# A trunk of feed-forward, Mamba and RWKV stages with split-precision matmuls

A Trainium2 kernel in Tile, and a series of changes to it. Each change is traced through the code, then its result is given.

Six stages run in the order of `plan`, each taking its input, with an RMS normalisation, from the eight `h` tiles and adding its result to their contents. `Stream` brings weight slabs from DRAM through the `raw` tag over SP; ScalarE and a subtraction split each one into `whi` and `wlo`, and `mm3` forms three products per matmul into PSUM. In `Ffn`, slabs `2 * self.OWN` to `2 * KF - 1` are not split by the stream: `operands` reads them as `gate` and `up`, forms block sums in two `sums` tiles and splits those for the seven products per unit in `units`. `out_phase` multiplies by the output slabs, normalises, and starts the next stage, while `store` splits sixteen RWKV slabs early and parks them in DRAM. Tile generates the semaphores and assigns the slots, and `manual_schedule` blocks keep the written order on the engines they name.

## The inputs

The reference program's inputs, by name, type and shape:

~~~text
x: float32 [1, 512, 1024]
norms: float32 [2, 6, 1024]
ffn_w_in: float32 [2, 2, 1024, 5632]
ffn_w_out: float32 [2, 2, 2816, 1024]
m_in_proj: float32 [1, 1024, 6176]
m_conv_w: float32 [1, 4, 4096]
m_conv_b: float32 [1, 4096]
m_dt_bias: float32 [1, 32]
m_A_log: float32 [1, 32]
m_D: float32 [1, 32]
m_norm_w: float32 [1, 2048]
m_out_proj: float32 [1, 2048, 1024]
r_mix: float32 [1, 6, 1024]
r_w_rkv: float32 [1, 3, 1024, 1024]
r_w_o: float32 [1, 1024, 1024]
r_w0: float32 [1, 1024]
r_w1: float32 [1, 1024, 64]
r_w2: float32 [1, 64, 1024]
r_a0: float32 [1, 1024]
r_a1: float32 [1, 1024, 64]
r_a2: float32 [1, 64, 1024]
r_v0: float32 [0, 1024]
r_v1: float32 [0, 1024, 32]
r_v2: float32 [0, 32, 1024]
r_g1: float32 [1, 1024, 128]
r_g2: float32 [1, 128, 1024]
r_k_k: float32 [1, 1024]
r_k_a: float32 [1, 1024]
r_r_k: float32 [1, 16, 64]
r_lnx_w: float32 [1, 1024]
r_lnx_b: float32 [1, 1024]
~~~

## The kernel

This version passes the check below. Parts that the changes do not touch are left out, as marked.

~~~python
from contextlib import ExitStack
from itertools import chain
import numpy as np
import concourse.bass as bass
import concourse.bacc as bacc
import concourse.tile as tile
from concourse import mybir
from concourse.bass_utils import run_bass_kernel_spmd
F32 = mybir.dt.float32
F32R = mybir.dt.float32r
I32 = mybir.dt.int32
AF = mybir.ActivationFunctionType
ALU = mybir.AluOpType
ORDERED = {mybir.EngineType.Activation, mybir.EngineType.DVE, mybir.EngineType.Pool}
PSUM = bass.MemoryType.PSUM
DRAM = bass.MemoryType.DRAM
P = 128
T = 512
HT = 256
HALF = (slice(0, 256), slice(256, 512))
SLAB = 1024
D = 1024
KD = D // P
DFF = 2816
KF = DFF // P
EPS = 1e-6
MG = 8
MH = 32
MEPS = 1e-5
V_NORM = 0
V_CW = 96
V_CB = V_CW + 128
V_D = V_CB + 32
V_NW = V_D + 16
V_DT = V_NW + 16
V_AL = V_DT + 1
V_MIX = V_AL + 32
V_W0 = V_MIX + 48
V_A0 = V_W0 + 8
V_KK = V_A0 + 8
V_KA = V_KK + 8
V_RK = V_KA + 8
V_LW = V_RK + 8
V_LB = V_LW + 8
V_END = V_LB + 8
C_ID, C_ONE, C_TRI = 0, 128, 256
C_END = 384
R_SCAN, R_AB, R_G, R_BO, R_CM, R_SEL, R_SPR = 0, 512, 640, 1024, 1152, 1280, 1536
R_END = 2560
NP = 8
SQ = 8
S0 = "ttxxx"
S1 = "xxt"
SEQ = "s00ezN1x11NN10x110nxN00n0111222tt22NNx02x"
FIRST = "KlGlVltioHHtGGKziiGzK"
UNIT = "aagagahakkgaahtgkazvtaaoza"
UNIT_F = "afkkaghakgafgfhfafgfaavoafzttaaza"
DECAY = float(np.exp(-0.5))
REPS = 64e-5
def step(g, n=1):
    for _ in range(n):
        next(g, None)
class Stream:
    def __init__(self, nc, raw, split, dram, aps, stored, own, ahead=6, split_ahead=4):
        self.nc, self.raw, self.split, self.aps, self.own = nc, raw, split, aps, own
        self.kept = {i: [dram.tile([P, SLAB], F32, tag=f"{z}{i}", name=f"{z}_d") for z in ("khi", "klo")]
                     for i in range(stored[0], stored[0] + stored[1])}
        self.loaded, self.parts = [], []
        self.pos = 0
        self.lo_eng = nc.vector
        self.ahead, self.split_ahead = ahead, split_ahead
        self.limit = len(aps)
        self.hold = False
    def load(self, upto):
        while len(self.loaded) < min(upto + 1, self.limit):
            i = len(self.loaded)
            self.loaded.append(None if i in self.kept else self._raw(i))
    def _raw(self, i):
        ap = self.aps[i]
        n = ap.shape[-1]
        t = self.raw.tile([P, SLAB], F32, tag="raw", name=f"raw{i}")
        self.nc.sync.dma_start(t[:, :n], ap)
        return t, n
    def places(self, i=""):
        return [self.split.tile([P, SLAB], F32R, tag=z, name=f"{z}{i}") for z in ("whi", "wlo")]
    def _parts(self, i, t, n, eng):
        hi, lo = self.places(i)
        self.nc.scalar.copy(hi[:, :n], t[:, :n])
        eng.tensor_tensor(out=lo[:, :n], in0=t[:, :n], in1=hi[:, :n].bitcast(F32), op=ALU.subtract)
        return hi, lo
    def _split(self, upto):
        while len(self.parts) < min(upto + 1, self.limit):
            i = len(self.parts)
            if i in self.own:
                self.parts.append(None)
# ... lines 96 to 104 left out
    def raws(self, i):
        self.load(i + 1)
        return [t for t, _ in self.loaded[i:i + 2]]
    def store(self, first, n):
        made = None
        for i in list(self.kept)[first:first + n]:
            t = self._raw(i)
            if made:
                self._send(*made)
            made = i, self._parts(i, *t, self.nc.vector)
            yield
        self._send(*made)
        yield
    def _send(self, i, parts):
        for z, d in zip(parts, self.kept[i]):
            self.nc.sync.dma_start(d, z.bitcast(F32))
    def pause_after(self, n):
        self.limit = self.pos + n
    def resume(self):
        self.limit = len(self.aps)
        self.load(self.pos + 3)
    def prefetch(self, i=None):
        i = self.pos - 1 if i is None else i
        self.load(i if self.hold else i + self.ahead)
        self._split(i if self.hold else i + self.split_ahead)
    def load_ahead(self, n):
        self.load(self.pos - 1 + n)
    def parts_ahead(self, n):
        self._split(self.pos - 1 + n)
    def get(self):
        i = self.pos
        self.pos += 1
        self.prefetch(i)
        return self.parts[i]
class Stage:
    TAIL = 4
    def __init__(self, t, gi, scale):
        self.t, self.nc, self.gi, self.scale, self.rows = t, t.nc, gi, scale, []
    def slabs(self):
        raise NotImplementedError
    def own(self):
        return ()
# ... lines 147 to 158 left out
    def factors(self):
        return self.t.vec[:, self.gi * 8:self.gi * 8 + 8]
    def ready(self, hf):
        self.sqs.append(self.t.squares(hf, SQ, None if hf else self.nc.gpsimd))
        self.rows.append(self.rms_rows(hf))
    def early(self, hf):
        return iter(())
    def rms_rows(self, hf):
        t = self.t
        t.row_sums(self.sqs[hf], 2)
        r = t.row_rstd(2, 1.0 / D, EPS, keep=self.keep(hf))
        yield
        self.spread(self.rs[:, HALF[hf]], t.row_spread(r, 2))
        yield
    def keep(self, hf):
        return None
    def spread(self, out, rows):
        self.nc.scalar.copy(out, rows)
    def head(self, hf):
        raise NotImplementedError
    def start(self):
        for hf in range(2):
            for k in range(KD):
                self.pre_x(hf, k)
            self.ready(hf)
            for _ in self.head(hf):
                pass
    def add(self, hf, k, z):
        h = self.t.h[k][:, HALF[hf]]
        self.t.tt(h, h, z, ALU.add, self.nc.gpsimd if k % 2 else self.nc.vector)
    def body(self, nxt):
        raise NotImplementedError
class Trunk:
    def __init__(self, ctx, tc, ins, out, plan=("ffn0", "mamba", "ffn1", "ffn2", "rwkv", "ffn3")):
        nc = self.nc = tc.nc
        self.tc, self.ins = tc, ins
        self.const = ctx.enter_context(tc.tile_pool(name="const", bufs=1))
        self.small = ctx.enter_context(tc.tile_pool(name="small", bufs=4))
        self.ps = ctx.enter_context(tc.tile_pool(name="ps", bufs=8, space=PSUM))
        self.dram = ctx.enter_context(tc.tile_pool(name="dram", bufs=1, space=DRAM))
        raw = ctx.enter_context(tc.tile_pool(name="raw", bufs=4))
        split = ctx.enter_context(tc.tile_pool(name="split", bufs=8))
        self.slots = ctx.enter_context(tc.tile_pool(name="slots", bufs=54))
        make = {"ffn": Ffn, "mam": Mamba, "rwk": Rwkv}
        gis = {"ffn0": 0, "mamba": 2, "ffn1": 4, "ffn2": 6, "rwkv": 8, "ffn3": 10}
        stages = [make[p[:3]](self, gis[p], 0.5 if p[0] == "f" else 1.0) for p in plan]
        slabs = [s.slabs() for s in stages]
        base = [sum(map(len, slabs[:i])) for i in range(len(plan))]
        own = set()
        for b, s in zip(base, stages):
            s.base = b
            own |= {b + i for i in s.own()}
        self.stream = Stream(nc, raw, split, self.dram, [ap for z in slabs for ap in z],
                             (base[plan.index("rwkv")] + 9, 16), own)
        self.h = [self.slot("h") for _ in range(KD)]
        x = ins["x"].rearrange("p (k t) -> p k t", k=KD)
        self.vec = self.const.tile([P, V_END], F32, tag="vec", name="vec")
        self.cst = self.const.tile([P, C_END], F32, tag="cst", name="cst")
        nc.scalar.dma_start(self.vec[:, :V_CW], ins["vec"][:, :V_CW])
        for hf in range(2):
            self.stream.load_ahead(hf + 1)
# ... lines 220 to 226 left out
        self.tri = self.cst[:, C_TRI:C_TRI + P]
        self.fill = iter(())
        self.new_rs()
        first = stages[0]
        first.start()
        for i, st in enumerate(stages):
            st.body(stages[i + 1] if i + 1 < len(stages) else Output(self, out))
    def slot(self, name, dtype=F32):
        return self.slots.tile([P, T], dtype, tag="s", name=name)
    def bank(self, name):
        return self.ps.tile([P, T], F32, tag="ps", name=name)
    def mm(self, out, lhsT, rhs, start, stop=True):
        self.nc.tensor.matmul(out, lhsT, rhs, start=start, stop=stop, skip_group_check=True)
    def mm3(self, out, w, x, start, stop):
        self.mm(out, w[0], x[0], start, False)
        self.mm(out, w[0], x[1], False, False)
        self.mm(out, w[1], x[0], False, stop)
    def parts(self, t):
        hh, hl = self.slot("hh", F32R), self.slot("hl", F32R)
# ... lines 246 to 248 left out
    def tt(self, out, a, b, op, eng=None):
        (eng or self.nc.vector).tensor_tensor(out=out, in0=a, in1=b, op=op)
    def stt(self, out, a, s, b, op0, op1):
        self.nc.vector.scalar_tensor_tensor(out=out, in0=a, scalar=s, in1=b, op0=op0, op1=op1)
    def rsqrt(self, y, x):
        for _ in self.rsqrt_steps(y, x):
            step(self.fill)
    def rsqrt_steps(self, y, x):
        nc = self.nc
        p, n = x.shape
        t, g = (self.slot(nm)[:p, :n] if n > 32 else self.small.tile([P, 32], F32, tag=nm, name=nm)[:p, :n]
# ... lines 260 to 264 left out
        self.stt(g, t, 1.50227, g, ALU.add, ALU.mult)
        yield
        self.tt(t, g, g, ALU.mult)
        self.stt(t, t, 64.0 / 9.0, x, ALU.mult, ALU.mult)
        yield
        self.stt(t, t, -10.0 / 3.0, t, ALU.add, ALU.mult)
        self.stt(y, t, 5.0, g, ALU.add, ALU.mult)
        yield
    def new_rs(self):
        self.rs_bank = self.bank("rs_bank")
    def row_sums(self, ssq, nb, acc=None):
        acc = self.rs_bank if acc is None else acc
        for b in range(nb):
            for j, s in enumerate(ssq):
                self.mm(acc[:, b:b + 1], s[:, b * P:(b + 1) * P], self.ones[:, 0:1],
                        start=(b == 0 and j == 0), stop=(j == len(ssq) - 1))
    def row_rstd(self, nb, mean, eps, acc=None, keep=None):
        acc = self.rs_bank if acc is None else acc
        ms = self.small.tile([P, 4], F32, tag="ms", name="ms")[:, :nb] if keep is None else keep
        if isinstance(eps, float):
            self.nc.vector.tensor_scalar(out=ms, in0=acc[:, :nb], scalar1=mean, scalar2=eps, op0=ALU.mult, op1=ALU.add)
        else:
            self.stt(ms, acc[:, :nb], mean, eps, ALU.mult, ALU.add)
        r = self.small.tile([P, 4], F32, tag="rr", name="rr")[:, :nb]
        self.rsqrt(r, ms)
        return r
    def row_spread(self, r, nb, rb=None):
        rb = self.rs_bank[:, HT:] if rb is None else rb
        for b in range(nb):
            self.mm(rb[:, b * P:(b + 1) * P], r[:, b:b + 1].broadcast_to([P, P]), self.ident, start=(b == 0))
        return rb
    def squares(self, hf, step, eng=None):
        res = []
        for k in range(KD):
            s2, h = self.slot("sq")[:, :HT], self.h[k][:, HALF[hf]]
            if k % 2 and not eng:
                self.tt(s2, h, h, ALU.mult)
            else:
                self.nc.scalar.square(s2, h)
            if k % step:
                self.tt(res[-1], res[-1], s2, ALU.add, eng or (self.nc.vector if hf else self.nc.gpsimd))
            else:
                res.append(s2)
        return res
    def out_phase(self, get, nk, gi, scale, nxt, side=None, wide=False, eps=None, more=iter(())):
        nc = self.nc
        mps = range(2) if wide else range(4)
        tail = nk if side and not wide else 0 if wide else nxt.TAIL
        deep = tail == 8 < nk
        whole = wide or not (side or deep)
        place, pairs, banks = {}, {}, []
        def by_tile(ms):
            for m in ms:
                b = self.bank(f"acc{m}")
                banks.append(b)
                for hf in range(2):
                    place[hf, m] = b[:, HALF[hf]]
        def by_half(hf, mps):
            for mp in mps:
                b = pairs[hf, mp] = self.bank(f"acc{hf}{mp}")
                for j in range(2):
                    place[hf, 2 * mp + j] = b[:, HALF[j]]
        if whole:
            by_tile(range(2 * len(mps)))
        else:
            for hf in range(1 if side else 2):
                by_half(hf, mps)
        one_half = bool(side) and not wide
        side = side or iter(())
        def cols(m, k):
            c = (k % 2 * 4 + m % 4 if wide else m) * P
            return slice(c, c + P)
        def mm(hf, m, k, w, x):
            c = cols(m, k)
            self.mm3(place[hf, m], [a[:, c] for a in w], [a[:, HALF[hf]] for a in x],
                     k == 0 and (hf, m // 2) in pairs and m % 2 == 0, k == nk - 1)
        def mm_all(m, k, w, x):
            c = cols(m, k)
            self.mm3(banks[m], [a[:, c] for a in w], x, k == 0, k == nk - 1)
        slab = lambda k: self.stream.get() if k % 2 == 0 or not wide else ws[-1]
        ws, xs = [], []
        order = ExitStack()
        if wide:
            order.enter_context(self.tc.manual_schedule(engines=ORDERED))
        for k in range(nk):
            if deep and k == nk - tail:
                self.stream.pause_after(tail)
            if not deep or k < nk - tail:
                ws.append(slab(k))
            xs.append(get(k))
            if k < nk - tail:
                for m in range(2 * len(mps)):
                    if whole:
                        mm_all(m, k, ws[-1], xs[-1])
                    else:
                        for hf in range(2):
                            mm(hf, m, k, ws[-1], xs[-1])
                step(side)
                if k % 2:
                    step(more)
            elif one_half:
                for m in range(KD):
                    mm(0, m, k, ws[-1], xs[-1])
                    step(side)
        for _ in side:
            pass
        order.close()
        def products(hf, ms):
            for m in ms:
                for k in range(nk - tail, nk):
                    mm(hf, m, k, ws[k], xs[k])
        def across(hf, mps, ks=range(0 if wide else nk - tail, nk)):
            for k in ks:
                if k == len(ws):
                    ws.append(slab(k))
                for mp in mps:
                    for m in (2 * mp, 2 * mp + 1):
                        mm(hf, m, k, ws[k], xs[k])
        tg, sqs = [[], []], [None, None]
        def square(sq, hf, m):
            nc.scalar.square(sq[:, HALF[m % 2]], place[hf, m])
        def squared(hf, mp, sq=None):
            if sq is None:
                sq = self.slot("sq")
                if (hf, mp) in pairs:
# ... lines 390 to 399 left out
        def scaled(hf, mp):
            for m in (2 * mp, 2 * mp + 1):
                scale_tile(hf, m)
        def scale_tile(hf, m):
            if m % 2 == 0:
                tg[hf].append(self.slot("tg"))
            g = self.vec[:, gi * 8 + m:gi * 8 + m + 1]
            nc.vector.tensor_scalar(out=tg[hf][m // 2][:, HALF[m % 2]], in0=place[hf, m], scalar1=g, scalar2=None,
                                    op0=ALU.mult)
        def evac(hf, mp):
            squared(hf, mp)
            scaled(hf, mp)
        last = isinstance(nxt, Output)
        def norm(hf):
            self.row_sums([sqs[hf]], 2)
            r = self.row_rstd(2, 1.0 / D / scale ** 2, eps[hf] if eps else EPS / scale ** 2)
            yield
            rb = self.row_spread(r, 2)
            def times(mp):
                v = tg[hf][mp].rearrange("p (j t) -> p j t", j=2)
                self.tt(v, v, rb.unsqueeze(1).broadcast_to([P, 2, HT]), ALU.mult)
# ... lines 421 to 424 left out
            for mp in range(4):
                for k in (2 * mp, 2 * mp + 1):
                    nxt.add(hf, k, tg[hf][mp][:, HALF[k % 2]])
                if mp < 3 - last:
                    times(mp + 1 + last)
                for k in (2 * mp, 2 * mp + 1):
                    nxt.pre_x(hf, k)
                yield
            yield from nxt.early(hf)
        def run(ops):
            for i in ops:
# ... lines 436 to 439 left out
                elif i in "012":
                    nxt.pair(int(i))
                elif i in "st":
                    self.stream.lo_eng = nc.vector if i == "s" else nc.gpsimd
                    self.stream.parts_ahead(len(self.stream.parts) - self.stream.pos + 1)
                    self.stream.lo_eng = nc.vector
                else:
                    if i == "N":
                        self.fill = xa
                    step({"x": xa, "y": xb, "q": pb}.get(i, nb))
                    self.fill = iter(())
        with self.tc.manual_schedule(engines=ORDERED):
            if wide:
                for mp in mps:
                    for hf in range(2):
# ... lines 455 to 457 left out
                ws[:] = []
                self.stream.pause_after(nk // 2)
                across(0, (2, 3))
                evac(0, 2)
# ... lines 462 to 464 left out
                for i in range(4):
                    across(1, (2,), range(i * nk // 4, (i + 1) * nk // 4))
                    step(na, (1, 1, 2, 2)[i])
                evac(1, 2)
# ... lines 469 to 472 left out
            else:
                if one_half:
                    by_half(1, mps)
                for mp in range(4):
                    if deep and mp % 2 == 0:
                        across(0, (mp, mp + 1))
                    elif tail < min(nk, 8):
                        products(0, (2 * mp, 2 * mp + 1))
                    evac(0, mp)
# ... lines 482 to 496 left out
                for mp in range(4):
                    if deep:
                        for i in range(2):
                            ks = nk - tail + 4 * i
                            across(1, (mp,), range(ks, ks + 4))
                            if mp == 3 and i == 0:
                                run(S1)
                            step(na, (1, 6, 0, 0, 1, 0, 0, 0)[2 * mp + i])
                        if mp < 3:
# ... lines 506 to 524 left out
            else:
# ... lines 526 to 538 left out
                nxt.ready(1)
                hb = nxt.head(1)
                step(hb, 5)
                step(rows)
                for _ in hb:
                    pass
            if not deep:
                self.stream.hold = False
                self.stream.prefetch()
    def proj(self, outs, x, t0, n, m=P, step=P, first=True, side=None):
        for k in range(KD):
            for o, w, c in outs:
                self.mm3(o, [a[:, c + k * step: c + k * step + m] for a in w], [a[:, t0:t0 + n] for a in x[k]],
                         first and k == 0, k == KD - 1)
            if side and k in (3, 7):
                next(side, None)
class Output(Stage):
    def __init__(self, t, out):
        self.t, self.nc, self.rows = t, t.nc, []
        self.o = out.rearrange("p (k t) -> p k t", k=KD)
    def add(self, hf, k, z):
        self.t.tt(z, z, self.t.h[k][:, HALF[hf]], ALU.add, self.nc.gpsimd if k % 2 else self.nc.vector)
        (self.nc.scalar if hf and k % 2 == 0 else self.nc.sync).dma_start(self.o[:, k, HALF[hf]], z)
    def pre_x(self, hf, k):
        pass
    def ready(self, hf):
        pass
    def head(self, hf):
        return iter(())
class Ffn(Stage):
    HEAD = 2
    OWN = 5
    KEPT = (0, 1, KF - 2, KF - 1)
    def slabs(self):
        f = {0: 0, 4: 1, 6: 2, 10: 3}[self.gi]
        return [self.t.ins["win"][f, j] for j in range(2 * KF)] + [self.t.ins["wout"][f, j] for j in range(KF)]
    def own(self):
        return range(2 * self.OWN, 2 * KF)
    def factors(self):
        t = self.t
        g = t.small.tile([P, KD], F32, tag="gamma", name="gamma", bufs=2)
        self.nc.vector.tensor_scalar(out=g, in0=t.vec[:, self.gi * 8:self.gi * 8 + 8], scalar1=-1.0, scalar2=None,
                                     op0=ALU.mult)
        self.eps = []
        return g
    def keep(self, hf):
        self.eps.append(self.t.small.tile([P, 2], F32, tag="eps", name="eps"))
        return self.eps[hf]
    def spread(self, out, rows):
        self.nc.scalar.mul(out, rows, -1.0)
    def head(self, hf):
        t = self.t
        if hf == 0:
            self.hw = [t.stream.get() for _ in range(2 * self.HEAD)]
            self.hb, self.hid = [], {}
        banks = [t.bank("head") for _ in range(self.HEAD)]
        self.hb.append(banks)
        for k in range(KD):
            for j in range(self.HEAD):
                for i in range(2):
                    ms = slice(k * P, (k + 1) * P)
                    t.mm3(banks[j][:, HALF[i]], [a[:, ms] for a in self.hw[2 * j + i]],
                          [a[:, HALF[hf]] for a in self.x[k]], k == 0 and i == 0, k == KD - 1)
            yield
    def start(self):
# ... lines 604 to 606 left out
        def tile(hf, m):
            for k in range(KD):
                t.mm3(self.hb[hf][m // 2][:, HALF[m % 2]], [a[:, k * P:(k + 1) * P] for a in self.hw[m]],
                      [a[:, HALF[hf]] for a in self.x[k]], k == 0 and m % 2 == 0, k == KD - 1)
        for hf in range(2):
            for k in range(KD):
                self.pre_x(hf, k)
                if hf == 0 and k in (1, 7):
                    self.hw.append(t.stream.get())
            for m in range(2):
                tile(hf, m)
        for m in range(2, 2 * self.HEAD):
            self.hw.append(t.stream.get())
            for hf in range(2):
                tile(hf, m)
        self.ready(0)
        self.ready(1)
        t.stream.hold = False
        t.stream.prefetch()
    def gate(self, j, sl, n, gu):
        t = self.t
        g = t.slot("g")[:, :n]
        if j not in self.hid:
            self.hid[j] = t.slot("hid")
        t.tt(g, gu[0], self.rs[:, sl], ALU.mult)
        self.nc.scalar.activation(g, g, AF.Silu)
        t.stt(self.hid[j][:, sl], gu[1], -1.0, g, ALU.mult, ALU.mult)
    def park(self, j):
        if j not in self.KEPT:
            self.nc.sync.dma_start(self.hid_d[j], self.hid.pop(j))
    def fetch(self, j):
        if j < KF and j not in self.hid:
            self.hid[j] = self.t.slot("hid")
            self.nc.sync.dma_start(self.hid[j], self.hid_d[j])
    def sums(self, k):
        t, nc = self.t, self.nc
        f = []
        for q in (k, k + 4):
            f.append(t.slot("xf"))
            nc.scalar.mul(f[-1], t.h[q], self.gamma[:, q:q + 1])
        (y11, y12), (y21, y22) = ([z[:, sl] for sl in HALF] for z in f)
        ts = [t.slot("tf") for _ in range(2)]
        (t1, t2), (t3, t4) = ([z[:, sl] for sl in HALF] for z in ts)
        t.tt(t1, y11, y12, ALU.subtract)
        t.tt(t3, y22, y12, ALU.subtract)
        t.stt(t2, y22, -1.0, t1, ALU.mult, ALU.subtract)
        t.stt(t4, y21, -1.0, t2, ALU.mult, ALU.subtract)
        for z in ts:
            self.tsum.append(t.parts(z))
    def body(self, nxt):
        t, nc = self.t, self.nc
        self.hid_d = t.dram.tile([KF, P, T], F32, tag=f"hid{self.gi}", name="hid_d")
        self.tsum, self.w = [], {}
        def gates(hf):
            for j in range(self.HEAD):
                b = self.hb[hf][j]
                self.gate(j, HALF[hf], HT, [b[:, HALF[0]], b[:, HALF[1]]])
        def between():
            step(self.rows[1])
            yield
            gates(0)
            yield
            yield
            step(self.rows[1])
            gates(1)
        for _ in self.rows[0]:
            pass
        side = between()
        prep = None
        order = ExitStack()
        order.enter_context(t.tc.manual_schedule(engines=ORDERED | {mybir.EngineType.SP}))
        t.stream.limit = self.base + 2 * self.OWN + 2
        for j in range(self.HEAD, self.OWN):
            gu = []
            for i in range(2):
                gu.append(t.bank("gu"))
                t.proj([(gu[i], t.stream.get(), 0)], self.x, 0, T, side=side)
            for k in {self.HEAD: (0,), self.HEAD + 1: (1, 2), self.HEAD + 2: (3,)}.get(j, ()):
                self.sums(k)
            if j == self.OWN - 1:
                t.stream.limit = len(t.stream.aps)
                prep = self.operands(j + 1)
                step(prep, 3)
            self.gate(j, slice(0, T), T, gu)
            self.park(j)
        order.close()
        with t.tc.manual_schedule(engines=ORDERED | {mybir.EngineType.PE, mybir.EngineType.SP}):
            self.units(prep)
        t.out_phase(self.get, KF, self.gi + 1, self.scale, nxt, eps=self.eps_out(), more=self.store())
    def store(self):
        first, n = {0: (0, 6), 4: (6, 5), 6: (11, 5)}.get(self.gi, (0, 0))
        return self.t.stream.store(first, n) if n else iter(())
    def eps_out(self):
        for e in self.eps:
            self.nc.vector.tensor_scalar(out=e, in0=e, scalar1=EPS / self.scale ** 2, scalar2=None, op0=ALU.mult)
        return self.eps
    def get(self, k):
        self.fetch(k + 4)
        return self.first[k] if k < len(self.first) else self.t.parts(self.hid.pop(k))
    def operands(self, j):
        t, nc = self.t, self.nc
        gate, up = t.stream.raws(self.base + 2 * j)
        a11, a12, a21, a22 = gate[:, :T], gate[:, T:], up[:, :T], up[:, T:]
        sums = [t.stream.raw.tile([P, SLAB], F32, tag="sums", name="sums", bufs=2) for _ in range(2)]
        s1, s2, s3, s4 = (z[:, c:c + T] for z in sums for c in (0, T))
        t.stream.load(self.base + 2 * j + 3)
        (g_h, g_l), (u_h, u_l), (s_h, s_l), (r_h, r_l) = w = [t.stream.places() for _ in range(4)]
        self.w[j] = {1: (w[0], 0), 2: (w[0], T), 4: (w[1], 0), 5: (w[2], 0), 6: (w[2], T), 7: (w[3], 0), 3: (w[3], T)}
        def low(lo, x, hi):
            t.tt(lo, x, hi.bitcast(F32), ALU.subtract)
        nc.scalar.copy(g_h, gate)
        t.tt(s1, a21, a22, ALU.add)
        t.tt(s2, s1, a11, ALU.add)
        yield
        nc.scalar.copy(s_h, sums[0])
        t.tt(s3, a11, a21, ALU.add)
        t.tt(s4, a12, s2, ALU.add)
        yield
        nc.scalar.copy(u_h[:, :T], a22)
        low(g_l, gate, g_h)
        low(u_l[:, :T], a22, u_h[:, :T])
        yield
        low(s_l, sums[0], s_h)
        nc.scalar.copy(r_h, sums[1])
        low(r_l, sums[1], r_h)
        yield
    def units(self, prep):
        t, nc = self.t, self.nc
        A, B = HALF
        xs = {1: [[z[:, A] for z in self.x[k]] for k in range(4)], 2: [[z[:, A] for z in self.x[k + 4]] for k in range(4)],
              3: [[z[:, B] for z in self.x[k + 4]] for k in range(4)]}
        for q, o, sl in ((5, 0, A), (6, 0, B), (7, 1, A), (4, 1, B)):
            xs[q] = [[z[:, sl] for z in self.tsum[2 * k + o]] for k in range(4)]
        self.x, self.tsum = [], []
        one, two, side, diff = {}, {}, {}, {}
        def product(j, q, out, first, last):
            if j not in self.w:
                return
            (hi, lo), c = self.w[j].pop(q)
            for k in range(4):
                cs = slice(c + k * P, c + (k + 1) * P)
                t.mm3(out(j), [hi[:, cs], lo[:, cs]], xs[q][k], first and k == 0, last and k == 3)
        r1, r2, r5 = lambda j: one[j][:, A], lambda j: two[j][:, A], lambda j: two[j][:, B]
        inside = lambda j: self.OWN <= j < KF
        self.first = []
        for _ in prep:
            pass
        for j in range(self.OWN, KF + 2):
            y, z = j - 1, j - 2
            if inside(j):
                one[j], two[j], side[j], diff[j] = t.bank("one"), t.bank("two"), t.slot("side"), t.slot("diff")[:, A]
                product(j, 1, r1, True, False)
                nc.scalar.copy(side[j][:, A], r1(j))
            if inside(y):
                t.tt(diff[y], diff[y], r1(y), ALU.add)
            if inside(j):
                product(j, 5, r5, True, False)
                nc.scalar.copy(diff[j], r5(j))
            if inside(z):
                g = side[z]
                t.tt(g, two[z], g, ALU.add)
                t.tt(g, g, self.rs, ALU.mult)
            nxt = self.operands(j + 1) if inside(j + 1) else self.out_parts(j)
            step(nxt)
            if inside(y):
                product(y, 4, r1, False, True)
            if inside(z):
                nc.scalar.activation(g, g, AF.Silu)
            step(nxt)
            if inside(j):
                product(j, 6, r1, False, False)
                product(j, 2, r2, False, True)
                nc.scalar.copy(side[j][:, B], r1(j))
            step(nxt)
            if inside(z):
                hid = self.hid[z] = t.slot("hid")
                t.tt(hid[:, A], g[:, A], r1(z), ALU.mult)
                t.tt(hid[:, B], g[:, B], diff[z], ALU.mult)
                self.park(z)
                for d in (one, two, side, diff):
                    del d[z]
            if inside(y):
                product(y, 3, r5, False, True)
            step(nxt)
            if inside(j):
                product(j, 7, r1, False, False)
    def out_parts(self, j):
        t, n = self.t, 2 * (j - KF + 1)
        t.stream.pos = self.base + 2 * KF
        if j > KF:
            return
# ... lines 798 to 805 left out
class Mamba(Stage):
    def slabs(self):
        ins = self.t.ins
        return [ins["mdt"]] + [ins["min"][j] for j in range(48)] + [ins["mout"][j] for j in range(16)]
    def head(self, hf):
        t = self.t
        if hf == 0:
            self.hw = [t.stream.get() for _ in range(4)]
            self.dtb, self.xb, self.hb = t.bank("dt"), t.bank("x0"), []
        b = t.bank("head")
# ... lines 816 to 826 left out
    def softplus(self, out, x, n):
        t, nc = self.t, self.nc
        sm = lambda nm: t.small.tile([P, P], F32, tag="sp_" + nm, name=nm, bufs=1)[:, :n]
        e, s, q, p = sm("e"), sm("s"), sm("q"), sm("p")
        t.stt(e, x, -1.0, x, ALU.mult, ALU.max)
        nc.scalar.activation(e, e, AF.Exp, scale=-1.0)
        nc.vector.tensor_scalar(out=s, in0=e, scalar1=2.0, scalar2=None, op0=ALU.add)
        nc.vector.reciprocal(out=s, in_=s)
# ... lines 835 to 842 left out
    def body(self, nxt):
        t, nc = self.t, self.nc
        vec, rs = t.vec, self.rs
        sm = lambda nm: t.small.tile([P, P], F32, tag="m_" + nm, name=nm, bufs=1)
        rows_d = t.dram.tile([2, MH, T], F32, tag="mrows", name="mrows")
        yn_d = t.dram.tile([2 * MG, P, T], F32, tag="myn", name="myn")
# ... lines 849 to 864 left out
        def scaled(bank):
            r = t.slot("raw")
            t.tt(r, bank, rs, ALU.mult)
            return r
# ... lines 869 to 919 left out
        def load(g):
            rows[g], erows[g] = [], []
            for h in range(4 * g, 4 * g + 4):
                for i, lst in ((0, rows), (1, erows)):
                    lst[g].append(t.slot("row"))
                    nc.sync.dma_start(lst[g][-1], rows_d[i, h:h + 1, :].broadcast_to([P, T]))
        def ssd(g, Bf, Cf, x0, x1, z0, z1):
# ... lines 927 to 1012 left out
            yield
        def project(side=None):
            o = t.bank("pj")
            t.proj([(o, t.stream.get(), 0)], self.x, 0, T, side=side)
            return o
        yl, yp = [], []
        def ahead(loads, parts):
            for k in range(len(yl), min(loads, 2 * MG)):
                yl.append(t.slot("yn"))
# ... lines 1022 to 1038 left out
        for n in range(7, 6 * MG + 1):
# ... lines 1040 to 1060 left out
            if s in (1, 3):
                *_, (feats[g][s - 1], feats[g][s]) = conv([(feats[g][i], 16 + 8 * i + g if i < 2 else 2 * g + i - 2)
                                                         for i in (s - 1, s)])
        def get(k):
            ahead(k + 5, k + 3)
            return yp[k]
# ... lines 1067 to 1073 left out
class Rwkv(Stage):
    HEAD = 4
    MORE = 2
    TAIL = 8
# ... lines 1078 to 1082 left out
    def pre_x(self, hf, k):
        pass
    def ready(self, hf):
        pass
    def early(self, hf):
        t = self.t
        sq = t.squares(hf, 4, self.nc.vector)
        if hf == 0:
            self.h_d = t.dram.tile([KD, P, T], F32, tag="rh", name="rh")
            self.om = t.small.tile([P, 48], F32, tag="om", name="om", bufs=1)
# ... lines 1093 to 1099 left out
        yield
    def mix(self, i, sl, xs, head=False):
        t, nc, prev = self.t, self.nc, None
        a, b = max(sl.start, 1), sl.stop
        def split(k, m, x):
            nc.scalar.copy(x[0][:, sl], m[:, sl])
            t.tt(x[1][:, sl], m[:, sl], x[0][:, sl].bitcast(F32), ALU.subtract,
                 nc.gpsimd if head or k % 3 != 2 else nc.vector)
        def shift(k, m, x):
            c = V_MIX + i * 8 + k
            t.stt(m[:, a:b], self.u[k][:, a - 1:b - 1], t.vec[:, c:c + 1], m[:, a:b], ALU.mult, ALU.add)
# ... lines 1111 to 1140 left out
    def products(self):
        for k in range(KD):
            self.keys(1, k)
            yield
# ... lines 1145 to 1159 left out
    def body(self, nxt):
# ... lines 1161 to 1164 left out
        k_d = t.dram.tile([NP, P, T], F32, tag="rk", name="rk")
        gd = t.dram.tile([P, 4, NP, P], F32, tag="rgd", name="rgd")
        td = t.dram.tile([P, 2, 32, 32], F32, tag="rtd", name="rtd")
        rd = t.dram.tile([P, 32, 32], F32, tag="rrd", name="rrd")
        ard = t.dram.tile([4, 2, P, 4, 256], F32, tag="rard", name="rard")
        bkd = t.dram.tile([4, 2, P, 4, 256], F32, tag="rbkd", name="rbkd")
# ... lines 1171 to 1186 left out
        sm = lambda nm, n: t.small.tile([P, n], F32, tag=nm, name=nm, bufs=1)
# ... lines 1188 to 1196 left out
        epc = t.small.tile([P, NP, 8], F32, tag="epc", name="epc", bufs=1)
        t.stream.split_ahead = 3
        t.stream.pause_after(27 - len(self.pk))
        def col_sums(acc, j, sq, np=NP):
            n = sq.shape[1]
            t.mm(acc[:2 * np, :n], sel[:, 16 * j:16 * j + 2 * np], sq, j == 0, j == np - 1)
# ... lines 1203 to 1223 left out
        def project(x):
            o = t.bank("pj")
            t.proj([(o, t.stream.get(), 0)], x, 0, T)
            return o
# ... lines 1228 to 1290 left out
        for tag in ("whi", "wlo"):
            z = t.stream.split.tile([P, SLAB], F32, tag=tag, name="abd")
            nc.gpsimd.memset(z, 0.0)
            abd.append(z)
        def lora2(rows, i):
            o = t.bank("lora2")
            t.mm3(o, [a[rows, i * P:(i + 1) * P] for a in w2a2], [a[rows, :] for a in wah], True, True)
            return o
# ... lines 1299 to 1303 left out
        def load_k(i):
            ks[i] = t.slot("k")
            nc.sync.dma_start(ks[i], k_d[i])
# ... lines 1307 to 1318 left out
        def operands(i):
            en, al, e, rows = st.pop(i)
            k = ks.pop(i)
            ar = t.stream.split.tile([P, SLAB], F32, tag="whi", name="ars")
            bk = t.stream.split.tile([P, SLAB], F32, tag="wlo", name="bks")
            kr, m = t.slot("kr"), t.slot("m")
            nc.scalar.activation(m, al, AF.Identity, scale=hka[:, i:i + 1], bias=ka1[:, i:i + 1])
            nc.scalar.activation(al, al, AF.Identity, scale=-0.5, bias=half[:, 0:1])
            t.stt(kr, k, nkk[:, i:i + 1], rows, ALU.mult, ALU.mult)
            t.tt(m, m, k, ALU.mult, nc.gpsimd)
            t.tt(far(bk), qs(m), qs(en), ALU.mult, nc.gpsimd)
            a4, k4, e4 = near(ar), qs(kr), qs(e)
            t.tt(a4[:, :, :, 1:], k4[:, :, :, 1:], e4[:, :, :, :63], ALU.mult)
            nc.scalar.copy(a4[:, :, :, 0:1], k4[:, :, :, 0:1])
            b5 = abd[i % 2].rearrange("p (q s h t) -> p q s h t", q=4, s=2, h=2)
            for h in range(2):
                hp = slice(h * 64, h * 64 + 64)
                nc.scalar.copy(b5[hp, :, :, h, :], a4[hp])
            t.tt(al, al, kr, ALU.mult)
            t.tt(near(bk), qs(al), qs(en), ALU.mult)
            nc.scalar.copy(epc[:, i, :], c8(e)[:, :, 63])
            st[i] = ar, bk, e
# ... lines 1341 to 1345 left out
        def gram(i):
# ... lines 1347 to 1351 left out
            return pm
        def keep(i, pm):
            gs = t.slot("gs")
            nc.scalar.copy(gs, pm)
            nc.sync.dma_start(gd[:, :, i, :], gs.rearrange("p (c t) -> p c t", c=4))
        def invert():
            tm = [t.stream.raw.tile([P, 32, 32], F32, tag="raw", name="tm") for _ in range(2)]
# ... lines 1359 to 1385 left out
        def buffers(gq):
            z2 = [t.stream.split.tile([P, SLAB], F32, tag=tag, name="arb") if gq else
                  t.stream.raw.tile([P, SLAB], F32, tag="raw", name="arb") for tag in ("whi", "wlo")]
# ... lines 1389 to 1397 left out
        def load(cq, gq):
            un = units[cq, gq] = {"ar": [], "bk": []}
            for j in range(2):
                for nm, src in (("ar", ard), ("bk", bkd)):
                    z = t.slot(nm)
                    nc.sync.dma_start(z.rearrange("p (i x) -> p i x", i=2), src[cq, gq, :, 2 * j:2 * j + 2, :])
                    un[nm].append(z)
            for il in range(4):
                for h in range(2):
                    hp = slice(64 * h, 64 * h + 64)
                    nc.sync.dma_start(arb[gq][il][hp].rearrange("p (c h t) -> p c h t", c=2, h=2)[:, :, h, :],
                                      ard[cq, gq, hp, il, :].rearrange("p (c t) -> p c t", c=2))
# ... lines 1410 to 1420 left out
        def prep(cq, gq):
# ... lines 1422 to 1424 left out
            g4 = [t.stream.split.tile([P, SLAB], F32, tag="whi" if gq else "wlo", name="G") for _ in range(2)]
# ... lines 1426 to 1460 left out
            def products():
                for il in range(4):
                    rv = rk[:, il * P:(il + 1) * P]
                    for c2 in range(2):
                        o = 192 * c2
                        t.stt(rv[:, c2 * 64:c2 * 64 + 64], part(ar, il)[:, o:o + 64], ps(4 * gq + il, V_RK),
                              part(bk, il)[:, o:o + 64], ALU.mult, ALU.mult)
                    if il % 2:
                        yield
                nc.scalar.copy(rkp[0], rk)
                t.tt(rkp[1], rk, rkp[0].bitcast(F32), ALU.subtract, nc.gpsimd)
                yield
# ... lines 1473 to 1514 left out
            return {"g": grams(), "v": values(), "h": decayed(), "k": products(), "z": corner(), "t": turned(), "o": bonus()}
        def steps(ops, **more):
            for c in ops:
                step({**side, **more}[c])
# ... lines 1519 to 1579 left out
        def places():
            for gq in range(2):
                inverses(0, gq)
                yield
            y_n.extend(zeros() for _ in range(2))
            yield
# ... lines 1586 to 1666 left out
        def split(i, sl):
            nc.scalar.copy(xo[i][0][:, sl], ys[i][:, sl])
            t.tt(xo[i][1][:, sl], ys[i][:, sl], xo[i][0][:, sl].bitcast(F32), ALU.subtract)
# ... lines 1670 to 1746 left out
def kernel(**inputs):
    nc = bacc.Bacc("TRN2", target_bir_lowering=False, num_devices=1)
    arrays = layouts(inputs)
    ins = {k: nc.dram_tensor(f"in_{k}_dram", v.shape, mybir.dt.from_np(v.dtype), kind="ExternalInput").ap()
           for k, v in arrays.items()}
    out = nc.dram_tensor("out_0_dram", (P, KD * T), F32, kind="ExternalOutput").ap()
# ... lines 1753 to 1758 left out
~~~

## The check

Each version is built for the chip and then run in the instruction-level simulator with its race detector on. The run must end, and the outputs must be finite and agree with the reference within bounds. A version can fail by a data race (a PSUM bank conflict among them), a semaphore race, a deadlock, NaN or inf, wrong values, a read of memory that it has not written, or a refusal by the build. The simulator fills memory that was never written with NaN and refuses most reads of bytes that still belong to an earlier tile. Tile gives a tile its slot at its first write; tiles of one tag take their slots in the order in which the code first writes them, while other ready work may be reordered; a deadlock over slots is found when the kernel is built.

## Change 1, to the kernel above

~~~diff
--- before.py
+++ after.py
@@ -196,9 +196,9 @@
         self.small = ctx.enter_context(tc.tile_pool(name="small", bufs=4))
         self.ps = ctx.enter_context(tc.tile_pool(name="ps", bufs=8, space=PSUM))
         self.dram = ctx.enter_context(tc.tile_pool(name="dram", bufs=1, space=DRAM))
-        raw = ctx.enter_context(tc.tile_pool(name="raw", bufs=4))
+        raw = ctx.enter_context(tc.tile_pool(name="raw", bufs=5))
         split = ctx.enter_context(tc.tile_pool(name="split", bufs=8))
-        self.slots = ctx.enter_context(tc.tile_pool(name="slots", bufs=54))
+        self.slots = ctx.enter_context(tc.tile_pool(name="slots", bufs=56))
         make = {"ffn": Ffn, "mam": Mamba, "rwk": Rwkv}
         gis = {"ffn0": 0, "mamba": 2, "ffn1": 4, "ffn2": 6, "rwkv": 8, "ffn3": 10}
         stages = [make[p[:3]](self, gis[p], 0.5 if p[0] == "f" else 1.0) for p in plan]
@@ -280,12 +280,12 @@
                         start=(b == 0 and j == 0), stop=(j == len(ssq) - 1))
     def row_rstd(self, nb, mean, eps, acc=None, keep=None):
         acc = self.rs_bank if acc is None else acc
-        ms = self.small.tile([P, 4], F32, tag="ms", name="ms")[:, :nb] if keep is None else keep
+        ms = self.small.tile([P, 32], F32, tag="ms", name="ms")[:, :nb] if keep is None else keep
         if isinstance(eps, float):
             self.nc.vector.tensor_scalar(out=ms, in0=acc[:, :nb], scalar1=mean, scalar2=eps, op0=ALU.mult, op1=ALU.add)
         else:
             self.stt(ms, acc[:, :nb], mean, eps, ALU.mult, ALU.add)
-        r = self.small.tile([P, 4], F32, tag="rr", name="rr")[:, :nb]
+        r = self.small.tile([P, 32], F32, tag="rr", name="rr")[:, :nb]
         self.rsqrt(r, ms)
         return r
     def row_spread(self, r, nb, rb=None):
@@ -674,8 +674,9 @@
         side = between()
         prep = None
         order = ExitStack()
-        order.enter_context(t.tc.manual_schedule(engines=ORDERED | {mybir.EngineType.SP}))
-        t.stream.limit = self.base + 2 * self.OWN + 2
+        order.enter_context(t.tc.manual_schedule(engines=ORDERED))
+        ahead = t.stream.ahead
+        t.stream.ahead = 4
         for j in range(self.HEAD, self.OWN):
             gu = []
             for i in range(2):
@@ -690,8 +691,9 @@
             self.gate(j, slice(0, T), T, gu)
             self.park(j)
         order.close()
-        with t.tc.manual_schedule(engines=ORDERED | {mybir.EngineType.PE, mybir.EngineType.SP}):
+        with t.tc.manual_schedule(engines=ORDERED | {mybir.EngineType.PE}):
             self.units(prep)
+        t.stream.ahead = ahead
         t.out_phase(self.get, KF, self.gi + 1, self.scale, nxt, eps=self.eps_out(), more=self.store())
     def store(self):
         first, n = {0: (0, 6), 4: (6, 5), 6: (11, 5)}.get(self.gi, (0, 0))
@@ -707,7 +709,7 @@
         t, nc = self.t, self.nc
         gate, up = t.stream.raws(self.base + 2 * j)
         a11, a12, a21, a22 = gate[:, :T], gate[:, T:], up[:, :T], up[:, T:]
-        sums = [t.stream.raw.tile([P, SLAB], F32, tag="sums", name="sums", bufs=2) for _ in range(2)]
+        sums = [t.stream.raw.tile([P, SLAB], F32, tag="raw", name="sums") for _ in range(2)]
         s1, s2, s3, s4 = (z[:, c:c + T] for z in sums for c in (0, T))
         t.stream.load(self.base + 2 * j + 3)
         (g_h, g_l), (u_h, u_l), (s_h, s_l), (r_h, r_l) = w = [t.stream.places() for _ in range(4)]
~~~

The change puts `sums` under tag `raw` with five buffers, enlarges `slots`, `ms` and `rr`, drops SP from the manual order, and replaces the early `stream.limit` with `ahead = 4`. Two things are to be checked: whether five `raw` slots hold everything live when `operands` first writes the second of `sums`, and whether the unsplit slabs loaded under `ahead = 4` leave `sums` the slots they need.

In `ffn0`, `self.base` is 0 and `OWN` is 5, so `operands(5)` takes slabs 10 and 11 as `gate` and `up`. Its first write to the second of `sums` is `t.tt(s3, a11, a21, ALU.add)`, which reads both slabs. The first of `sums` is also live there: `t.tt(s4, a12, s2, ALU.add)` reads it and writes the second. That makes four `raw` tiles for this unit alone.

With `ahead = 4`, the `get` calls for slabs 6, 7, 8 and 9 load slabs 10, 11, 12 and 13. These are own slabs, so `_split` does `self.parts.append(None)` and frees none. Slabs 12 and 13 are read by `operands(6)`, whose `s1` and `s2` go into a third `sums` tile, behind the second in the tag's order.

Slabs 10 to 13 and the first of `sums` fill five slots; a sixth is needed. `s3` waits for a slot; slabs 10 and 11 wait for `s3`; the first of `sums` waits for `s4`, which writes the tile without a slot; slabs 12 and 13 wait for the third `sums`. Nothing is released, so the build ends in a deadlock.

Verdict: it deadlocks.

Result: the version deadlocked.

~~~text
DeadlockException: Deadlock detected!
Tile sums_790 (needed by I-803, InstTensorTensor from kernel.py::250) is waiting for a slot of tag 'raw' of pool 'raw' (bufs=5); all of that tag's slots are held by raw10_622, raw11_649, raw12_718, raw13_745, sums_789.
If the tiles on a line above must be live at the same time, raise bufs= for their tag or give some of them another tag.
  line 1755, in kernel: with tile.TileContext(nc) as tc, ExitStack() as ctx:
~~~

## Change 2, to the kernel above

~~~diff
--- before.py
+++ after.py
@@ -196,9 +196,9 @@
         self.small = ctx.enter_context(tc.tile_pool(name="small", bufs=4))
         self.ps = ctx.enter_context(tc.tile_pool(name="ps", bufs=8, space=PSUM))
         self.dram = ctx.enter_context(tc.tile_pool(name="dram", bufs=1, space=DRAM))
-        raw = ctx.enter_context(tc.tile_pool(name="raw", bufs=4))
+        raw = ctx.enter_context(tc.tile_pool(name="raw", bufs=3))
         split = ctx.enter_context(tc.tile_pool(name="split", bufs=8))
-        self.slots = ctx.enter_context(tc.tile_pool(name="slots", bufs=54))
+        self.slots = ctx.enter_context(tc.tile_pool(name="slots", bufs=56))
         make = {"ffn": Ffn, "mam": Mamba, "rwk": Rwkv}
         gis = {"ffn0": 0, "mamba": 2, "ffn1": 4, "ffn2": 6, "rwkv": 8, "ffn3": 10}
         stages = [make[p[:3]](self, gis[p], 0.5 if p[0] == "f" else 1.0) for p in plan]
@@ -280,12 +280,12 @@
                         start=(b == 0 and j == 0), stop=(j == len(ssq) - 1))
     def row_rstd(self, nb, mean, eps, acc=None, keep=None):
         acc = self.rs_bank if acc is None else acc
-        ms = self.small.tile([P, 4], F32, tag="ms", name="ms")[:, :nb] if keep is None else keep
+        ms = self.small.tile([P, 32], F32, tag="ms", name="ms")[:, :nb] if keep is None else keep
         if isinstance(eps, float):
             self.nc.vector.tensor_scalar(out=ms, in0=acc[:, :nb], scalar1=mean, scalar2=eps, op0=ALU.mult, op1=ALU.add)
         else:
             self.stt(ms, acc[:, :nb], mean, eps, ALU.mult, ALU.add)
-        r = self.small.tile([P, 4], F32, tag="rr", name="rr")[:, :nb]
+        r = self.small.tile([P, 32], F32, tag="rr", name="rr")[:, :nb]
         self.rsqrt(r, ms)
         return r
     def row_spread(self, r, nb, rb=None):
@@ -674,8 +674,9 @@
         side = between()
         prep = None
         order = ExitStack()
-        order.enter_context(t.tc.manual_schedule(engines=ORDERED | {mybir.EngineType.SP}))
-        t.stream.limit = self.base + 2 * self.OWN + 2
+        order.enter_context(t.tc.manual_schedule(engines=ORDERED))
+        ahead = t.stream.ahead
+        t.stream.ahead = 4
         for j in range(self.HEAD, self.OWN):
             gu = []
             for i in range(2):
@@ -684,14 +685,14 @@
             for k in {self.HEAD: (0,), self.HEAD + 1: (1, 2), self.HEAD + 2: (3,)}.get(j, ()):
                 self.sums(k)
             if j == self.OWN - 1:
-                t.stream.limit = len(t.stream.aps)
                 prep = self.operands(j + 1)
                 step(prep, 3)
             self.gate(j, slice(0, T), T, gu)
             self.park(j)
         order.close()
-        with t.tc.manual_schedule(engines=ORDERED | {mybir.EngineType.PE, mybir.EngineType.SP}):
+        with t.tc.manual_schedule(engines=ORDERED | {mybir.EngineType.PE}):
             self.units(prep)
+        t.stream.ahead = ahead
         t.out_phase(self.get, KF, self.gi + 1, self.scale, nxt, eps=self.eps_out(), more=self.store())
     def store(self):
         first, n = {0: (0, 6), 4: (6, 5), 6: (11, 5)}.get(self.gi, (0, 0))
@@ -707,7 +708,7 @@
         t, nc = self.t, self.nc
         gate, up = t.stream.raws(self.base + 2 * j)
         a11, a12, a21, a22 = gate[:, :T], gate[:, T:], up[:, :T], up[:, T:]
-        sums = [t.stream.raw.tile([P, SLAB], F32, tag="sums", name="sums", bufs=2) for _ in range(2)]
+        sums = [t.stream.raw.tile([P, SLAB], F32, tag="raw", name="sums") for _ in range(2)]
         s1, s2, s3, s4 = (z[:, c:c + T] for z in sums for c in (0, T))
         t.stream.load(self.base + 2 * j + 3)
         (g_h, g_l), (u_h, u_l), (s_h, s_l), (r_h, r_l) = w = [t.stream.places() for _ in range(4)]
~~~

The change cuts `raw` to three buffers shared with `sums`, enlarges `slots`, `ms` and `rr`, unorders SP, and replaces both `stream.limit` assignments with `ahead = 4`. Two things are to be checked: whether `gate`, `up`, the next loads and both `sums` get `raw` slots without waiting on their own later readers, and whether `invert` and `buffers` can hold their `raw` tiles with three slots.

`ffn0` starts at slab 0, and its loop calls `get` for slabs 4 to 9. With `ahead = 4` the last four of those calls load slabs 10, 11, 12 and 13 before `operands(5)` is entered. All four are own slabs, which `_split` leaves alone. Slabs 10, 11 and 12 take the three `raw` slots, and the load of slab 13 needs a fourth.

Slab 11 is read by `t.tt(s1, a21, a22, ALU.add)` and slab 10 by `t.tt(s2, s1, a11, ALU.add)`. Both write the first of `sums`, which now shares the tag and is first written after slab 13. Slab 12 is read by `operands(6)`, further behind. So slab 13 waits for slabs 10 to 12, they wait for `sums`, and `sums` stands behind slab 13: a deadlock, with SP ordered or not.

A second fault lies behind it: four slabs and two `sums` are six tiles for three slots. Slab 13 is met first because its load precedes both. The two `tm` tiles of `invert` and those of `buffers` come stages later in the same tag.

Verdict: it deadlocks.

Result: the version deadlocked.

~~~text
DeadlockException: Deadlock detected!
Tile raw13_745 (needed by I-746, InstDMACopy from kernel.py::82) is waiting for a slot of tag 'raw' of pool 'raw' (bufs=3); all of that tag's slots are held by raw10_622, raw11_649, raw12_718.
If the tiles on a line above must be live at the same time, raise bufs= for their tag or give some of them another tag.
  line 1754, in kernel: with tile.TileContext(nc) as tc, ExitStack() as ctx:
~~~

## Change 3, to the kernel above

~~~diff
--- before.py
+++ after.py
@@ -306,7 +306,7 @@
             else:
                 res.append(s2)
         return res
-    def out_phase(self, get, nk, gi, scale, nxt, side=None, wide=False, eps=None, more=iter(())):
+    def out_phase(self, get, nk, gi, scale, nxt, side=None, wide=False, eps=None, more=iter(()), when=()):
         nc = self.nc
         mps = range(2) if wide else range(4)
         tail = nk if side and not wide else 0 if wide else nxt.TAIL
@@ -360,13 +360,13 @@
                         for hf in range(2):
                             mm(hf, m, k, ws[-1], xs[-1])
                 step(side)
-                if k % 2:
+                if k in when:
                     step(more)
             elif one_half:
                 for m in range(KD):
                     mm(0, m, k, ws[-1], xs[-1])
                     step(side)
-        for _ in side:
+        for _ in chain(side, more):
             pass
         order.close()
         def products(hf, ms):
~~~

The change steps `more` in `out_phase` only at the `k` listed in a new argument `when`, empty by default, and drains the rest after the loop. Two things are to be checked: whether the drained `store` gets `whi` and `wlo` slots while the tail `ws` and prefetched parts hold theirs, and whether its `_raw` loads get `raw` slots behind slabs the stream has already loaded.

`store` makes n + 1 steps, and with `when` empty all of them run in the drain. Before a stage with `TAIL` 4, `ws` and `xs` are complete there. The last `get`, slab i, has split no further than i + 4, so four tail pairs and four prefetched pairs hold at most eight `whi` and eight `wlo` slots. The first stored pairs then wait for `ws[18]` to `ws[21]`. Their `products` matmuls read `ws` and `xs` and write banks first written in the loop, and `evac` reads those banks: nothing of the store. `order` is entered only `if wide`, and the ordered block opens after the drain, so that work may pass the waiting copies. Later pairs reuse slots that `_send` has read. Before `Rwkv`, parts 14 to 17 hold four slots; the readers of `ws[10]` to `ws[13]` are already traced.

The last `get` loads to i + 6 and splits to i + 4, so two of four `raw` slots hold unsplit slabs. Each `_raw` tile of the store is released by its own copy and subtraction, so two slots serve them in turn. All 6 + 5 + 5 kept slabs are written.

Verdict: it passes the check.

Result: the version passed the check.

## Change 4, to the kernel above

~~~diff
--- before.py
+++ after.py
@@ -196,9 +196,9 @@
         self.small = ctx.enter_context(tc.tile_pool(name="small", bufs=4))
         self.ps = ctx.enter_context(tc.tile_pool(name="ps", bufs=8, space=PSUM))
         self.dram = ctx.enter_context(tc.tile_pool(name="dram", bufs=1, space=DRAM))
-        raw = ctx.enter_context(tc.tile_pool(name="raw", bufs=4))
+        raw = ctx.enter_context(tc.tile_pool(name="raw", bufs=5))
         split = ctx.enter_context(tc.tile_pool(name="split", bufs=8))
-        self.slots = ctx.enter_context(tc.tile_pool(name="slots", bufs=54))
+        self.slots = ctx.enter_context(tc.tile_pool(name="slots", bufs=56))
         make = {"ffn": Ffn, "mam": Mamba, "rwk": Rwkv}
         gis = {"ffn0": 0, "mamba": 2, "ffn1": 4, "ffn2": 6, "rwkv": 8, "ffn3": 10}
         stages = [make[p[:3]](self, gis[p], 0.5 if p[0] == "f" else 1.0) for p in plan]
@@ -280,12 +280,12 @@
                         start=(b == 0 and j == 0), stop=(j == len(ssq) - 1))
     def row_rstd(self, nb, mean, eps, acc=None, keep=None):
         acc = self.rs_bank if acc is None else acc
-        ms = self.small.tile([P, 4], F32, tag="ms", name="ms")[:, :nb] if keep is None else keep
+        ms = self.small.tile([P, 32], F32, tag="ms", name="ms")[:, :nb] if keep is None else keep
         if isinstance(eps, float):
             self.nc.vector.tensor_scalar(out=ms, in0=acc[:, :nb], scalar1=mean, scalar2=eps, op0=ALU.mult, op1=ALU.add)
         else:
             self.stt(ms, acc[:, :nb], mean, eps, ALU.mult, ALU.add)
-        r = self.small.tile([P, 4], F32, tag="rr", name="rr")[:, :nb]
+        r = self.small.tile([P, 32], F32, tag="rr", name="rr")[:, :nb]
         self.rsqrt(r, ms)
         return r
     def row_spread(self, r, nb, rb=None):
@@ -674,8 +674,9 @@
         side = between()
         prep = None
         order = ExitStack()
-        order.enter_context(t.tc.manual_schedule(engines=ORDERED | {mybir.EngineType.SP}))
-        t.stream.limit = self.base + 2 * self.OWN + 2
+        order.enter_context(t.tc.manual_schedule(engines=ORDERED))
+        ahead = t.stream.ahead
+        t.stream.ahead = 4
         for j in range(self.HEAD, self.OWN):
             gu = []
             for i in range(2):
@@ -684,14 +685,14 @@
             for k in {self.HEAD: (0,), self.HEAD + 1: (1, 2), self.HEAD + 2: (3,)}.get(j, ()):
                 self.sums(k)
             if j == self.OWN - 1:
-                t.stream.limit = len(t.stream.aps)
                 prep = self.operands(j + 1)
                 step(prep, 3)
             self.gate(j, slice(0, T), T, gu)
             self.park(j)
         order.close()
-        with t.tc.manual_schedule(engines=ORDERED | {mybir.EngineType.PE, mybir.EngineType.SP}):
+        with t.tc.manual_schedule(engines=ORDERED | {mybir.EngineType.PE}):
             self.units(prep)
+        t.stream.ahead = ahead
         t.out_phase(self.get, KF, self.gi + 1, self.scale, nxt, eps=self.eps_out(), more=self.store())
     def store(self):
         first, n = {0: (0, 6), 4: (6, 5), 6: (11, 5)}.get(self.gi, (0, 0))
@@ -707,7 +708,7 @@
         t, nc = self.t, self.nc
         gate, up = t.stream.raws(self.base + 2 * j)
         a11, a12, a21, a22 = gate[:, :T], gate[:, T:], up[:, :T], up[:, T:]
-        sums = [t.stream.raw.tile([P, SLAB], F32, tag="sums", name="sums", bufs=2) for _ in range(2)]
+        sums = [t.stream.raw.tile([P, SLAB], F32, tag="raw", name="sums") for _ in range(2)]
         s1, s2, s3, s4 = (z[:, c:c + T] for z in sums for c in (0, T))
         t.stream.load(self.base + 2 * j + 3)
         (g_h, g_l), (u_h, u_l), (s_h, s_l), (r_h, r_l) = w = [t.stream.places() for _ in range(4)]
~~~

The change puts `sums` under tag `raw` with five buffers, enlarges `slots`, `ms` and `rr`, unorders SP, and replaces both `stream.limit` assignments in `Ffn.body` with `ahead = 4`. Two things are to be checked: whether five `raw` slots cover two pairs of slabs and both `sums` in `operands`, and whether `stream.limit` already admits every slab that `Ffn.body` asks for when it is entered.

`operands(5)` in `ffn0` works on slabs 10 and 11. The `get` calls for slabs 6 to 9, with `ahead = 4`, have by then loaded slabs 10 to 13, and `_split` appends `None` for each, being own slabs. Two pairs therefore hold four of the five `raw` slots. `t.tt(s1, a21, a22, ALU.add)` gives the fifth to the first of `sums`. `t.tt(s3, a11, a21, ALU.add)` then needs a sixth for the second.

That instruction itself reads `gate` and `up`, so slabs 10 and 11 stay until it has run. The first of `sums` stays until `t.tt(s4, a12, s2, ALU.add)` has read `s2`, and that one writes the second of `sums` too. Slabs 12 and 13 stay until `operands(6)` has summed them into another `sums` tile, which follows the second in the tag's order. All five holders wait for the tile that waits for them: a deadlock.

`Stream.__init__` sets `self.limit = len(aps)`, and `ffn0` is first in `plan`, so slabs 10 to 13 are admitted and the limit does not decide.

Verdict: it deadlocks.

Result: the version deadlocked.

~~~text
DeadlockException: Deadlock detected!
Tile sums_790 (needed by I-803, InstTensorTensor from kernel.py::250) is waiting for a slot of tag 'raw' of pool 'raw' (bufs=5); all of that tag's slots are held by raw10_622, raw11_649, raw12_718, raw13_745, sums_789.
If the tiles on a line above must be live at the same time, raise bufs= for their tag or give some of them another tag.
  line 1754, in kernel: with tile.TileContext(nc) as tc, ExitStack() as ctx:
~~~
